# A change to a kernel

A Trainium2 kernel in raw Bass. Each change is traced through the code before it is run; then its result is given, and at the end why.

## The inputs

From the reference program:

~~~python
D_MODEL = 2048
BATCH = 1
SEQ = 256
DEPTH = 2
CHUNK = 64
MIX_WIDTH = D_MODEL
EPS = 1e-6
HEAD_DIM_A = 64
N_HEADS_A = (MIX_WIDTH // 2) // HEAD_DIM_A
N_KV_A = 4
GROUP_A = N_HEADS_A // N_KV_A
WINDOW = 128
WINDOW_CHUNKS = WINDOW // CHUNK
Q_BLOCK = 128
HIST = WINDOW_CHUNKS * CHUNK
KEY_SPAN = Q_BLOCK + HIST
NUM_BUCKETS = 32
MAX_DISTANCE = 128
LRU_WIDTH = MIX_WIDTH // 2
LRU_BLOCKS = 16
LRU_BLOCK_DIM = LRU_WIDTH // LRU_BLOCKS
CONV_WIDTH = 4
LRU_C = 8.0
HEAD_DIM_C = 128
N_HEADS_C = MIX_WIDTH // HEAD_DIM_C
SB_BLOCK = 128
D_FF = 4 * D_MODEL
Q_COLS = N_HEADS_A * HEAD_DIM_A
KV_COLS = N_KV_A * HEAD_DIM_A
OFF_K = Q_COLS
OFF_V = OFF_K + KV_COLS
OFF_X = OFF_V + KV_COLS
OFF_G = OFF_X + LRU_WIDTH
EVEN_IN = OFF_G + LRU_WIDTH
ODD_IN = 3 * MIX_WIDTH
N_EVEN = (DEPTH + 1) // 2
N_ODD = DEPTH // 2
kernel_name = "chunk_causal_hybrid_swa_rglru_stickbreak"
~~~

The reference program's inputs, by name, type and shape:

~~~text
x: float32 [1, 256, 2048]
rel_bias: float32 [32, 16]
norm_mix: float32 [2, 2048]
even_w_in: float32 [1, 2048, 3584]
even_conv_w: float32 [1, 4, 1024]
even_conv_b: float32 [1, 1024]
even_gate_a_w: float32 [1, 16, 64, 64]
even_gate_a_b: float32 [1, 1024]
even_gate_x_w: float32 [1, 16, 64, 64]
even_gate_x_b: float32 [1, 1024]
even_lru_lambda: float32 [1, 1024]
even_sinks: float32 [1, 16]
even_w_out: float32 [1, 2048, 2048]
odd_w_in: float32 [1, 2048, 6144]
odd_w_out: float32 [1, 2048, 2048]
norm_mlp: float32 [2, 2048]
w_up: float32 [2, 2048, 8192]
w_down: float32 [2, 8192, 2048]
final_norm: float32 [2048]
~~~

## The kernel

This version passes the check below. Parts that the changes do not touch are left out, as marked.

~~~python
import math
from contextlib import ExitStack
import numpy as np
import concourse.bass as bass
from concourse import mybir
F32 = mybir.dt.float32
F32R = mybir.dt.float32r
BF16 = mybir.dt.bfloat16
ALU = mybir.AluOpType
ACT = mybir.ActivationFunctionType
AX_X = mybir.AxisListType.X
P = 128
EPS = 1e-6
NEG = -1e30
LRU_C = 8.0
KT = 16
GC = 256
SUB_KT = 4
MIX = 14 * 1024 + 520
# ... lines 20 to 26 stand in the diff
LRU_SIGMOID = (33, 38, 44, 51)
LRU_TANH = (34, 39, 46, 52)
LRU_SQRT = (35, 39, 46, 53)
LRU_SCAN = (36, 39, 47, 53)
LRU_OUT = (45, 51, 54, 56)
LRU_OUT_LO = 2
LRU_LAMBDA = 12
def bucket_ranges(rels, num_buckets=32, max_distance=128):
# ... lines 35 to 37 left out
    for at, rel in enumerate(rels):
# ... lines 39 to 53 left out
def build(nc, x, rel_bias, norm_mix, even_w_in, even_conv_w, even_conv_b, even_gate_a_w, even_gate_a_b,
          even_gate_x_w, even_gate_x_b, even_lru_lambda, even_sinks, even_w_out, odd_w_in, odd_w_out,
          norm_mlp, w_up, w_down, final_norm, out):
    _, S, D = x.shape
    TB = S // P
    NF = D // P
    DFF = w_up.shape[2]
    CHUNKS = DFF // D
    NB, HA = rel_bias.shape
# ... lines 63 to 66 left out
    w_even_in, w_even_out = even_w_in[0], even_w_out[0]
    w_odd_in, w_odd_out = odd_w_in[0], odd_w_out[0]
    EVEN_IN_COLS = [2 * 512, 0, 512, 3 * 512, 4 * 512, 5 * 512, 6 * 512]
# ... lines 70 to 76 left out
    Q_END = Q_MLP1 + 8 * CHUNKS
    ctx = ExitStack()
    with ctx:
        def sb(name, shape, dt=F32):
            return ctx.enter_context(nc.sbuf_tensor(name, shape, dt))
        def sem(name):
            return ctx.enter_context(nc.semaphore(name))
        raw = sb("raw", [P, RAW_SLOTS, SUB_KT, GC])
        w_split = sb("w_split", [P, SPLIT_SLOTS, 2, SUB_KT, GC], F32R)
        w_hi, w_lo = w_split[:, :, 0], w_split[:, :, 1]
# ... lines 87 to 95 left out
        lg = relu_sq[:, 0:6].rearrange("p (b a) s -> p b (a s)", a=2)
        ssq = sb("ssq", [P, S])
        sq_part = sb("sq_part", [P, TB, 4])
        sq_tok = sb("sq_tok", [P, TB])
        std = sb("std", [P, S + TB])
        rstd_all = sb("rstd", [P, S + TB])
        rstd = rstd_all[:, 0:S]
        rstd_tok = rstd_all[:, S:S + TB]
        ident = sb("ident", [P, P])
# ... lines 105 to 110 left out
        psum = ctx.enter_context(nc.psum_tensor("psum", [P, 8, 512], F32))
# ... lines 112 to 126 left out
        relT, start_at = carve(at, [32])
        rel_vec, start_at = carve(start_at, [REL])
        prow, start_at = carve(start_at, [2, P])
        rel_rows, start_at = carve(start_at, [P])
# ... lines 131 to 139 left out
        smx = sb("smx", [P, 8, 8])
# ... lines 141 to 143 left out
        sp, at = carve(at, [2, 384])
# ... lines 145 to 150 left out
        y_tok, at = carve(0, [TB, D])
        g_fin, at = carve(at, [D])
        assert at <= MIX
        rel_dram = nc.dram_tensor("rel_dram", [HA, REL], F32, kind="Internal").ap()
        G_MIX, G_MLP, G_FIN = (0, 16), (32, 48), 64
        C_W, C_B, C_BA, C_BX, C_LAM = 0, 4 * NL, 5 * NL, 6 * NL, 7 * NL
        LAST_NORM = 4
# ... lines 158 to 160 left out
        lo_done = sem("lo_done")
        pe_count = sem("pe_count")
        cross_done = sem("cross_done")
        bank_free = sem("bank_free")
        relu_done = sem("relu_done")
        sq_done = sem("sq_done")
        ff_ready = sem("ff_ready")
# ... lines 168 to 181 stand in the diff
        rel_in = sem("rel_in")
        rel_zero, rel_t = sem("rel_zero"), sem("rel_t")
        rel_out = sem("rel_out")
        bias_in = [sem("bias_in0"), sem("bias_in1")]
        bias_ready = sem("bias_ready")
        out_done = sem("out_done")
        stick_const = sem("stick_const")
        const_done = sem("const_done")
        par_pe = sem("par_pe")
        par_done = sem("par_done")
        lam_act = sem("lam_act")
        dve_seq = sem("dve_seq")
        act_seq = sem("act_seq")
        pool_seq = sem("pool_seq")
        kpad_zero, kpad_done = sem("kpad_zero"), sem("kpad_done")
        v_pe = sem("v_pe")
        v_done = sem("v_done")
# ... lines 199 to 212 stand in the diff
        def order(Q):
            return LATE_ORDERS[Q] if late(Q) else range(8)
        def after_sub(Q, s, wide):
            if isinstance(s, int) and s < 0:
                return 10 * Q
# ... lines 218 to 222 left out
        def after_half(Q, tb):
            return 10 * Q + 8 + 2 * tb
# ... lines 225 to 243 left out
        def rows_512(v):
            return v.rearrange("p (t a) n -> p t (a n)", a=2)
        def load_quad(eng, Q, w, row, col, wide, places=range(8)):
            for s in places:
                slot = s % RAW_SLOTS
                if not (isinstance(Q, int) and 8 * Q + s < RAW_SLOTS):
                    eng.wait_ge(lo_done, 8 * Q + s - RAW_SLOTS + 1)
                if wide:
                    src = w[bass.ds(row + s * 2 * P, 2 * P), bass.ds(col, 2 * GC)]
                    eng.dma_start(rows_512(raw[:, slot]), src.rearrange("(t p) n -> p t n", p=P)).then_inc(raw_in[slot], 16)
                    continue
                g, kq = divmod(order(Q)[s], 4)
                src = w[bass.ds(row + kq * SUB_KT * P, SUB_KT * P), bass.ds(col + g * GC, GC)]
                eng.dma_start(raw[:, slot], src.rearrange("(t p) n -> p t n", p=P)).then_inc(raw_in[slot], 16)
        def split_hi(act, Q, s, wide=False):
            v = s + AHEAD
            slot, rs = v % SPLIT_SLOTS, v % RAW_SLOTS
            act.wait_ge(raw_in[rs], 16 * (2 * Q + v // RAW_SLOTS + 1))
            if not (isinstance(Q, int) and 8 * Q + v < SPLIT_SLOTS):
                act.wait_ge(pe_count, after_sub(Q, v - SPLIT_SLOTS, wide))
            act.activation(w_hi[:, slot], raw[:, rs], ACT.Copy).then_inc(hi_done, 1)
        def split_lo(dve, Q, s):
            v = s + AHEAD
            slot, rs = v % SPLIT_SLOTS, v % RAW_SLOTS
            dve.wait_ge(hi_done, 8 * Q + v + 1)
            dve.tensor_tensor(w_lo[:, slot], raw[:, rs], w_hi[:, slot].bitcast(F32), ALU.subtract).then_inc(lo_done, 1)
        def pe_sub(pe, Q, s, pos, op, ready, base, first, after_wide):
            g, kq = s // 4, s % 4
            slot = pos % SPLIT_SLOTS
            pe.wait_ge(lo_done, 8 * Q + pos + 1)
            if first:
                n = SUB_KT * (kq + 1)
                pe.wait_ge(ready, base + n)
            for j in range(2):
                i = 2 * g + j
                if kq == 0 and not (isinstance(Q, int) and Q == 0):
                    pe.wait_ge(bank_free, 4 * Q - 4 + (2 * j + 2 if g else 0) if after_wide else 4 * Q - 4 + i + 1)
                for kt in range(SUB_KT):
                    k = SUB_KT * kq + kt
                    hi = (psum[:, i, 0:2 * S], w_hi[:, slot, kt, j * P:(j + 1) * P], op[:, k, :])
                    lo = (psum[:, i, 0:S], w_lo[:, slot, kt, j * P:(j + 1) * P], op[:, k, 0:S])
                    for n, (o, l, r) in enumerate((hi, lo) if k % 2 == 0 else (lo, hi)):
                        ins = nc.tensor.matmul(o, l, r, start=(k == 0 and n == 0), stop=(k == KT - 1 and n == 1),
# ... lines 287 to 291 left out
        def pe_sub_wide(pe, Q, s, op, ready, base, first, after_wide):
            slot, pair = s % SPLIT_SLOTS, first % 2
            pe.wait_ge(lo_done, 8 * Q + s + 1)
            if first == 0:
                n = 2 * (s + 1)
                pe.wait_ge(ready, even_out_tiles(n) if isinstance(Q, int) and Q == Q_EVEN_OUT else base + n)
            hi, lo = rows_512(w_hi[:, slot]), rows_512(w_lo[:, slot])
            for tb in range(TB):
                acc = psum[:, 2 * pair + tb]
                if s == 0:
                    pe.wait_ge(bank_free, 4 * Q - 4 + (0 if after_wide else tb + 1))
                for kt in range(2):
                    k = 2 * s + kt
                    xh, xl = op[:, k, tb * P:(tb + 1) * P], op[:, k, S + tb * P:S + (tb + 1) * P]
                    nc.tensor.matmul(acc, xh, hi[:, kt], start=(k == 0), stop=False)
                    nc.tensor.matmul(acc, xh, lo[:, kt], start=False, stop=False)
                    ins = nc.tensor.matmul(acc, xl, hi[:, kt], start=False, stop=(k == KT - 1))
                if s == 7:
                    ins.then_inc(pe_count, 1 + tb)
            if s < 7:
                ins.then_inc(pe_count, 1)
# ... lines 313 to 328 left out
        def turn_pair(pe, bank, k):
            for j in range(2):
                for tb in range(TB):
                    ins = nc.tensor.transpose(psum[:, bank, j * S + tb * P:j * S + (tb + 1) * P],
                                              h[:, tb, (k + j) * P:(k + j + 1) * P], ident[:])
            ins.then_inc(tr_pe, 1)
        def turn_act(act, nrm, bank, k):
            act.wait_ge(tr_pe, 8 * nrm + k // 2 + 1)
            for j in range(2):
                g = norm_cols[nrm] + k + j
                act.activation(hg_op[:, k + j, 0:S], psum[:, bank, j * S:(j + 1) * S], ACT.Copy,
                               scale=pcol[:, 0, g:g + 1]).then_inc(tr_hi, 1)
        def turn_dve(dve, nrm, bank, k):
            dve.wait_ge(tr_hi, KT * nrm + k + 2)
            for j in range(2):
                g = norm_cols[nrm] + k + j
                dve.scalar_tensor_tensor(hg_op[:, k + j, S:2 * S], psum[:, bank, j * S:(j + 1) * S], pcol[:, 0, g:g + 1],
                                         hg_op[:, k + j, 0:S].bitcast(F32), ALU.mult, ALU.subtract).then_inc(hg_ready, 1)
        def turn_hook(nrm, n, Q):
            first = 0 if n == 3 else 1
            def hook(which, eng, s):
# ... lines 350 to 356 left out
        def square_act(act, nrm, n, tb):
            if nrm + n + tb:
                act.wait_ge(sq_done_tok, 8 * nrm + 2 * n + tb)
            act.activation(sq_out, h[:, tb, 4 * P * n:4 * P * (n + 1)], ACT.Square,
                           accum_out=sq_part[:, tb, n:n + 1]).then_inc(sq_done_tok, 1)
        def residual(which, eng, Q, n, nrm):
            cols = bass.ds(4 * P * n, 4 * P)
            for tb in range(TB):
                if which == "dve":
                    eng.wait_ge(pe_count, after_half(Q, tb))
                    eng.tensor_tensor(h[:, tb, cols], h[:, tb, cols], psum[:, 2 * (n % 2) + tb], ALU.add).then_inc(bank_free, 2)
                elif nrm is not None:
                    eng.wait_ge(bank_free, 4 * Q + 2 * tb + 2)
                    if n == 0 and tb == 0:
                        eng.wait_ge(ssq_done, nrm)
                        eng.wait_ge(bank_free, 4 * Q)
                    square_act(eng, nrm, n, tb)
        def hidden(which, eng, Q, W, g, U, n0):
# ... lines 375 to 383 left out
            for i in (2 * g, 2 * g + 1):
                eng.wait_ge(bank_free, 4 * Q + i + 1)
                eng.scalar_tensor_tensor(relu[:, i], total[:, i], 0.0, rstd, ALU.max, ALU.mult).then_inc(relu_done, 1)
# ... lines 387 to 391 left out
        def projected(which, eng, Q, W, g, dst, scale):
# ... lines 393 to 396 left out
            for i in (2 * g, 2 * g + 1):
                eng.wait_ge(bank_free, 4 * Q + i + 1)
                eng.scalar_tensor_tensor(dst(i), total[:, i], scale, rstd, ALU.mult, ALU.mult).then_inc(proj_done, 1)
        def projected_wide(which, eng, Q, o):
            tb = 0 if which == "act" else 1
            v, acc, r = v_tok[:, tb, 4 * P * o:4 * P * (o + 1)], psum[:, 2 * (o % 2) + tb], rstd_tok[:, tb:tb + 1]
            eng.wait_ge(pe_count, after_half(Q, tb))
            eng.wait_ge(rstd_done, 2 + 1)
            if which == "act":
                eng.activation(v, acc, ACT.Copy, scale=r).then_inc(v_done, 1)
            else:
                eng.wait_ge(v_done, o + 1)
                eng.tensor_scalar(v, acc, r, None, ALU.mult).then_inc(bank_free, 4)
        def quad_pe(pe, Q, op, ready, base, after_wide, hook=None):
            for place, s in enumerate(order(Q)):
                pe_sub(pe, Q, s, place, op, ready, base, s < 4, after_wide)
                if hook:
                    hook("pe", pe, place)
        def quad_pe_wide(pe, Q, op, ready, base, nth, after_wide, hook=None):
            for s in range(8):
# ... lines 417 to 422 stand in the diff
                (split_hi if which == "act" else split_lo)(eng, Q, s)
                for g in range(2):
                    if s == places[g]:
                        leave(which, eng, g)
                if hook:
                    hook(which, eng, s)
        def quad_split_wide(which, eng, Q, leave, hook=None, until=8):
            for s in range(8):
                if s < until:
                    if which == "act":
                        split_hi(eng, Q, s, True)
                    else:
                        split_lo(eng, Q, s)
# ... lines 436 to 439 left out
        def norm_sum(dve, n):
            dve.wait_ge(sq_done_tok, 8 * (n + 1))
# ... lines 442 to 444 left out
            for tb in range(TB):
                ins = dve.tensor_scalar(ssq[:, tb * P:(tb + 1) * P], ident[:], sq_tok[:, tb:tb + 1], None, ALU.mult)
            ins.then_inc(ssq_done, 1)
        def norm(which, eng, n):
            if which == "pe":
                eng.wait_ge(ssq_done, n + 1)
                eng.wait_ge(hg_ready, KT * n + 12)
                nc.tensor.matmul(psum[:, 4, 0:S], ones[:], ssq[:], start=True, stop=True)
                for tb in range(TB):
                    ins = nc.tensor.matmul(psum[:, 4, S + tb:S + tb + 1], ssq[:, tb * P:(tb + 1) * P], ones[:, 0:1],
                                           start=True, stop=True)
                ins.then_inc(norm_pe, 1)
            elif which == "dve":
                eng.wait_ge(norm_pe, n + 1)
                eng.tensor_scalar(std[:], psum[:, 4, 0:S + TB], 1.0 / D, EPS, ALU.mult, ALU.add).then_inc(var_done, 1)
                eng.wait_ge(std_done, n + 1)
                eng.reciprocal(rstd_all[:], std[:]).then_inc(rstd_done, 1)
                eng.wait_ge(rstd_done, n + 1)
            elif which == "act":
                eng.wait_ge(var_done, n + 1)
                eng.activation(std[:], std[:], ACT.Sqrt).then_inc(std_done, 1)
        def norm_hook(n):
            place = 5 if n == 0 else 3
            def hook(which, eng, s):
# ... lines 469 to 472 left out
            return hook
        seq = {"act": 0, "dve": 0, "pool": 0}
        seq_sem = {"act": act_seq, "dve": dve_seq, "pool": pool_seq}
        def link(which, eng, *instructions):
            for ins in instructions:
# ... lines 478 to 489 stand in the diff
            sp.dma_start(sinks[:], even_sinks[0].partition_broadcast(P)).then_inc(sink_in, 16)
        def start_act_loads(act):
            act.dma_start(prow[32:64, 0], norm_mlp.rearrange("l (t p) -> (l t) p", p=P)).then_inc(norm_in, 16)
            act.dma_start(prow[64:80, 0], final_norm.rearrange("(t p) -> t p", p=P)).then_inc(norm_in, 16)
            act.wait_ge(rel_zero, 1)
            act.dma_start(rel_rows[0:NB, 0:HA], rel_bias).then_inc(rel_in, 16)
        def start_pool(pool):
            pool.memset(ident[:], 0.0).then_inc(pool_seq, 1)
# ... lines 498 to 500 left out
            pool.affine_select(out=ident[:], in_=ident[:], compare_op=ALU.not_equal, fill=1.0, base=0,
                               pattern=[[-1, P]], channel_multiplier=1).then_inc(const_done, 1)
            pool.affine_select(out=zmask[:], in_=zmask[:], compare_op=ALU.is_ge, fill=0.0, base=0,
                               pattern=[[-1, P]], channel_multiplier=1).then_inc(const_done, 1)
            pool.wait_ge(const_done, CONSTS - 1)
            pool.tensor_copy(ident_b[:], ident[:]).then_inc(const_done, 1)
            pool.wait_ge(rel_t, 1)
            for b, r0, r1 in RANGES:
                pool.tensor_copy(rel_vec[0:HA, r0:r1], relT[0:HA, b:b + 1].to_broadcast([HA, r1 - r0])).then_inc(pool_seq, 1)
            pool.wait_ge(pool_seq, 2 + len(RANGES))
            pool.dma_start(rel_dram, rel_vec[0:HA]).then_inc(rel_out, 16)
# ... lines 512 to 522 left out
        def stick_const_pool(pool):
            pool.wait_ge(ff_ready, KT)
# ... lines 525 to 527 left out
            pool.affine_select(out=ntri, in_=ntri, compare_op=ALU.is_ge, fill=0.0, base=0,
                               pattern=[[-1, P]], channel_multiplier=1).then_inc(stick_const, 1)
        def bias_pool(pool, g):
            if g >= 2:
                pool.wait_ge(swa_lg, 3 * (g - 1))
            pool.wait_ge(rel_out, 16)
            src = bass.AP(rel_dram.tensor, rel_dram.offset + 4 * g * REL, [[1, P], [REL, 4], [1, 2 * P]])
# ... lines 535 to 546 stand in the diff
        def start_pe(pe):
# ... lines 548 to 564 stand in the diff
            x_act_square(act, m)
        def x_dve_lo(dve, m):
            turn_dve(dve, 0, 4 + m % 4, 2 * m)
# ... lines 568 to 575 stand in the diff
            x_act_pair(act, 2)
            x_act_pair(act, 3)
            split_hi(act, 0, 2 - AHEAD)
        def start_dve(dve):
# ... lines 580 to 591 stand in the diff
            split_lo(dve, 0, 2 - AHEAD)
        def lru_par_pe(pe):
            pe.wait_ge(lru_in, 16 * 5)
            pe.wait_ge(hg_ready, KT)
            nc.tensor.transpose(psum[:, 5, 0:8 * NL], prow[0:8 * NL, 1], ident[0:8 * NL, 0:8 * NL]).then_inc(par_pe, 1)
        def lru_par_dve(dve):
            dve.wait_ge(par_pe, 3)
            dve.tensor_copy(pcol[:, 1, 0:8 * NL], psum[:, 5, 0:8 * NL]).then_inc(par_done, 1)
        def lambda_act(act):
            act.wait_ge(par_done, 2)
            act.preload_act_table_set("natural_log_exp_and_others")
            link("act", act, act.activation(lam[:, 0], pcol[:, 1, C_LAM:C_LAM + NL], ACT.Abs))
            link("act", act, act.activation(lam[:, 1], lam[:, 0], ACT.Exp, scale=-1.0))
            act.activation(lam[:, 2], lam[:, 1], ACT.Ln, bias=1.0).then_inc(lam_act, 1)
        def lambda_dve(dve):
# ... lines 607 to 609 left out
            dve.tensor_scalar(half_c, lam[:, 3], LRU_C / 2, None, ALU.mult).then_inc(lam_act, 1)
            dve.tensor_scalar(minus_c, lam[:, 3], -LRU_C, None, ALU.mult).then_inc(lam_act, 1)
        half_c, minus_c = lam[:, 0], lam[:, 1]
        stages = {w: {} for w in ("pe", "act", "dve")}
        def at_key(which, key, fn, *a):
            stages[which].setdefault(key, []).append((fn, a))
        def stage_hook(first_quad, base, Q):
            def hook(which, eng, s):
# ... lines 618 to 620 left out
        def kpad_act(act):
            act.wait_ge(proj_done, 2)
            act.wait_ge(kpad_zero, 2)
            for e in range(2):
                for half in range(2):
                    act.activation(k_pad[64 * half:64 * half + 64, e::2, half, :], kv_t[64 * e:64 * e + 64, 0:2, :],
                                   ACT.Copy).then_inc(kpad_done, 1)
        def v_pe_stage(pe):
            pe.wait_ge(proj_done, 4)
            for m in range(2):
                for tb in range(TB):
                    ins = nc.tensor.transpose(psum[:, 4, tb * 256 + m * P:tb * 256 + (m + 1) * P],
                                              kv_t[:, 2 + m, tb * P:(tb + 1) * P], ident[:])
            ins.then_inc(v_pe, 1)
        def vdup_act(act):
            act.wait_ge(v_pe, 1)
            for c in (0, 64):
                act.activation(vdup.rearrange("p t g c -> p (t g) c")[:, :, c:c + 64],
                               psum[:, 4].rearrange("p (x d) -> p x d", d=64), ACT.Copy).then_inc(vdup_done, 1)
        def before(keys, key):
            return sum(k < key for k in keys)
        def swa_qk_pe(pe, g):
# ... lines 643 to 654 left out
            for c in range(4):
                ins = nc.tensor.matmul(psum[:, 5 + c // 2, (c % 2) * S:(c % 2 + 1) * S], q_t[:, g % 2, c // 2, P:2 * P],
                                       k_pad[:, g, c % 2, :], start=True, stop=True)
            ins.then_inc(swa_qk, 1)
        SHAPES = ((4, P), (2, S), (2, S))
        def part(v, n):
            return v.rearrange("p (c s) -> p c s", c=SHAPES[n][0])
        def swa_bias_dve(dve, g):
# ... lines 663 to 667 left out
            for n, src in enumerate((b[:, :, 0:P], b[:, 0:2, :], b[:, 2:4, :])):
                dve.tensor_tensor(part(lg[:, n], n), part(psum[:, 4 + n], n), src, ALU.add).then_inc(swa_lg, 1)
        def swa_max_dve(dve, g):
            for n, (c0, c1) in enumerate(((0, 4), (4, 6), (6, 8))):
                dve.wait_ge(swa_lg, 3 * g + n + 1)
                ins = dve.tensor_reduce(smx[:, 0, c0:c1], part(lg[:, n], n), AX_X, ALU.max)
                if n < 2:
                    ins.then_inc(dve_seq, 1)
# ... lines 676 to 682 left out
            link("dve", dve, dve.tensor_tensor(rows(1), rows(0), sink, ALU.max))
            link("dve", dve, dve.tensor_scalar(smx[:, 2], smx[:, 1], -1.0, None, ALU.mult))
            dve.tensor_tensor(rows(3), rows(2), sink, ALU.add).then_inc(swa_soft, 1)
        def swa_exp_act(act, g, n):
            act.wait_ge(swa_soft, g + 1)
            for c in range(SHAPES[n][0]):
                p = part(lg[:, n], n)[:, c]
                at = (0, 4, 6)[n] + c
                act.activation(p, p, ACT.Exp, bias=smx[:, 2, at:at + 1],
                               accum_out=smx[:, 4, at:at + 1]).then_inc(swa_exp, 1)
            if n == 2:
                act.activation(smx[:, 5], smx[:, 3], ACT.Exp).then_inc(swa_exp, 1)
        def swa_norm_dve(dve, g):
# ... lines 696 to 711 stand in the diff
                pe.wait_ge(lru_act, 4 * before(LRU_GATES, key))
            for c in range(4):
                nc.tensor.transpose(psum[:, 7, c * P:(c + 1) * P], lg[:, 0, c * P:(c + 1) * P], ident[:])
            for blk in range(2):
                for c in range(4):
                    a = (c % 2) * S + blk * P
                    ins = nc.tensor.transpose(psum[:, 4 + blk, c * P:(c + 1) * P], lg[:, 1 + c // 2, a:a + P], ident[:])
            ins.then_inc(swa_tr, 1)
        def swa_trcopy_act(act, g):
            act.wait_ge(swa_tr, g + 1)
            for n, bank in enumerate((7, 4, 5)):
                act.activation(prob_t[:, n], psum[:, bank], ACT.Copy).then_inc(swa_pt, 1)
# ... lines 724 to 728 left out
        def swa_views(g, half):
            ph = slice(64 * half, 64 * half + 64)
            src = psum[ph, 6:8].rearrange("p b (m e q) -> p e m b q", m=2, e=2)[:, half]
            hi = ff_op[ph, 2 * g:2 * g + 2, 0:S].rearrange("p m (b q) -> p m b q", b=2)
            lo = ff_op[ph, 2 * g:2 * g + 2, S:2 * S].rearrange("p m (b q) -> p m b q", b=2)
            return src, hi, lo
        def swa_out_act(act, g):
            act.wait_ge(swa_av, g + 1)
            for half in range(2):
                src, hi, _ = swa_views(g, half)
                act.activation(hi, src, ACT.Copy).then_inc(swa_hi, 1)
        def swa_out_dve(dve, g):
            dve.wait_ge(swa_hi, 2 * (g + 1))
            for half in range(2):
                src, hi, lo = swa_views(g, half)
                dve.tensor_tensor(lo, src, hi.bitcast(F32), ALU.subtract).then_inc(ff_ready, 1)
        def lru_conv_dve(dve, m, taps):
# ... lines 746 to 751 left out
            for w in taps:
                if w < 3:
                    dve.wait_ge(lru_tap, 6 * m + 2 * (3 - w))
                for t in range(2):
                    ct = 2 * m + t
                    cw = pcol[:, 1, C_W + NL * w + ct:C_W + NL * w + ct + 1]
                    src, acc = xpad[:, t, w:w + S], xc[:, m % 2, t]
                    if w == 3:
                        ins = dve.tensor_scalar(acc, src, cw, pcol[:, 1, C_B + ct:C_B + ct + 1], ALU.mult, ALU.add)
                    else:
                        ins = dve.scalar_tensor_tensor(acc, src, cw, acc, ALU.mult, ALU.add)
                    ins.then_inc(lru_tap if w else lru_xc, 1)
        def lru_gates_pe(pe, m):
# ... lines 765 to 767 left out
            pe.wait_ge(swa_lg, 3 * before([k + SWA_BIAS for k in SWA_FIRST], key))
            pe.wait_ge(swa_pt, 3 * before([k + SWA_TRCOPY for k in SWA_FIRST], key))
            if m:
                pe.wait_ge(lru_act, 4 * m)
            for t in range(2):
                for n in range(2):
                    ins = nc.tensor.matmul(psum[:, 4 + t, n * S:(n + 1) * S], gate_w[:, n, 2 * m + t], xc[:, m % 2, t],
                                           start=True, stop=True)
                ins.then_inc(lru_gate, 1)
# ... lines 777 to 788 left out
        def lru_tanh_act(act, m):
            for t in range(2):
                ct = 2 * m + t
                act.wait_ge(lru_act, 4 * m + 2 * t + 2)
                act.activation(g_s[:, t], gr[:, t], ACT.Tanh, scale=half_c[:, ct:ct + 1]).then_inc(lru_tanh, 1)
                act.activation(g_a[:, t], gr[:, t], ACT.Exp, scale=minus_c[:, ct:ct + 1]).then_inc(lru_a, 1)
        def lru_sqrt_act(act, m):
            act.wait_ge(lru_tanh, 2 * (m + 1))
            act.activation(g_s, g_s, ACT.Sqrt).then_inc(lru_sqrt, 1)
        def lru_in_pool(pool, m):
            pool.wait_ge(bias_ready, 8)
            pool.wait_ge(lru_act, 4 * (m + 1))
            pool.tensor_tensor(gi, gi, xc[:, m % 2], ALU.mult).then_inc(lru_gx, 1)
        def lru_scan_dve(dve, m):
# ... lines 803 to 807 left out
            for t in range(2):
                dve.tensor_tensor_scan(hs[:, 2 * m + t], g_a[:, t], g_s[:, t], 0.0, ALU.mult, ALU.add).then_inc(lru_hs, 1)
# ... lines 810 to 814 left out
        def lru_hi_act(act, m):
            act.wait_ge(lru_y, m + 1)
            n = NL + 2 * m
            act.activation(ff_op[:, n:n + 2, 0:S], gl, ACT.Copy).then_inc(lru_yhi, 1)
        def lru_out_dve(dve, m):
            dve.wait_ge(lru_gelu, m + 1)
            dve.wait_ge(lru_hs, 2 * (m + 1))
            dve.tensor_tensor(gl, gl, hs[:, 2 * m:2 * m + 2], ALU.mult).then_inc(lru_y, 1)
# ... lines 823 to 825 left out
                n = NL + 2 * m + t
                dve.tensor_tensor(ff_op[:, n, S:2 * S], gl[:, t], ff_op[:, n, 0:S].bitcast(F32),
                                  ALU.subtract).then_inc(ff_ready, 1)
        for m, k in ((4, 0), (5, 0), (6, 1), (7, 1)):
            at_key("pe", k, x_pe_pair, m)
# ... lines 831 to 838 stand in the diff
        at_key("pe", 10, v_pe_stage)
        at_key("act", 11, vdup_act)
        for g, k in enumerate(SWA_FIRST):
            at_key("pe", k, swa_qk_pe, g)
            at_key("dve", k + SWA_BIAS, swa_bias_dve, g)
            at_key("dve", k + SWA_MAX, swa_max_dve, g)
            for n in range(3):
                at_key("act", k + SWA_EXP[n], swa_exp_act, g, n)
            at_key("dve", k + SWA_NORM, swa_norm_dve, g)
            at_key("pe", k + SWA_TR, swa_tr_pe, g)
            at_key("act", k + SWA_TRCOPY, swa_trcopy_act, g)
            at_key("pe", k + SWA_AV, swa_av_pe, g)
            at_key("act", k + SWA_OUT, swa_out_act, g)
# ... lines 852 to 865 left out
        def even_in_leave(Q):
            q = Q - Q_EVEN_IN
            def leave(which, eng, g):
                scale = 1.0
# ... lines 870 to 872 left out
                elif q <= 2:
                    scale = 64 ** -0.5
# ... lines 875 to 913 left out
        def softplus_dve(dve, n):
            dve.wait_ge(sb_ln, n + 1)
            s = sp[:, n % 2]
            dve.scalar_tensor_tensor(s, psum[:, 4 + n % 2, 0:384], 0.0, s, ALU.max, ALU.add).then_inc(sb_sp, 1)
# ... lines 918 to 940 left out
        def out_act(act, n):
            act.wait_ge(sb_av, n + 1)
            act.activation(ff_op[:, n, 0:S], psum[:, 6 + n % 2, 0:S], ACT.Copy).then_inc(sb_hi, 1)
# ... lines 944 to 953 left out
        def odd_in_leave(Q):
            o = Q - Q_ODD_IN
            def leave(which, eng, g=None):
                scale = 1.0
# ... lines 958 to 963 left out
                else:
                    scale = P ** -0.5
# ... lines 966 to 971 left out
        def both(*hooks):
            def hook(which, eng, s):
                for f in hooks:
                    f(which, eng, s)
            return hook
        def run_quad(which, eng, Q, w, row, col, op, ready, base, leave, hook=None, after_wide=False):
            if which == "sp":
                load_quad(eng, Q, w, row, col, False, range(RAW_SLOTS, 8) if isinstance(Q, int) and Q == 0 else range(8))
            elif which == "pe":
                quad_pe(eng, Q, op, ready, base, after_wide, hook)
            else:
                quad_split(which, eng, Q, leave, hook)
        def run_quad_wide(which, eng, Q, w, row, col, op, ready, base, leave, nth, hook=None, after_wide=True, until=8):
# ... lines 985 to 991 stand in the diff
            for n, col in enumerate(cols):
                hook = stage_hook(Q0, key0, Q0 + n)
                if n == 0:
                    hook = both(norm_hook(nrm), hook)
                if n == 0 and nrm:
                    hook = both(turn_hook(nrm, 3, Q0 - 1), hook)
                if n < wide:
                    run_quad_wide(which, eng, Q0 + n, w, 0, col, hg_op, hg_ready, KT * nrm, leave_of(Q0 + n), n, hook)
                else:
                    run_quad(which, eng, Q0 + n, w, 0, col, hg_op, hg_ready, KT * nrm, leave_of(Q0 + n), hook,
                             wide > 0 and n == wide)
        def mixer_out(which, eng, w, Q0, base, nrm, first_quad, key0):
            for n in range(4):
                hook = stage_hook(first_quad, key0, Q0 + n)
                if n:
                    hook = both(hook, turn_hook(nrm, n - 1, Q0 + n - 1))
                def leave(which, eng, n=n):
                    residual(which, eng, Q0 + n, n, nrm)
                run_quad_wide(which, eng, Q0 + n, w, 0, 512 * n, ff_op, ff_ready, base, leave, n, hook, n > 0)
        def mlp(which, eng, layer, Q0, W0, A0, nrm):
            wu, wd = w_up[layer], w_down[layer]
            U0 = 4 * CHUNKS * layer
            last_layer = nrm + 1 == LAST_NORM
            def up(c, g, hook=None, after_wide=False):
                Q = Q0 + 8 * c + g
                run_quad(which, eng, Q, wu, 0, D * c + 512 * g, hg_op, hg_ready, KT * nrm,
                         lambda which, eng, grp: hidden(which, eng, Q, W0 + 4 * c + g, grp, U0 + 4 * c + g, 4 * g),
                         hook, after_wide)
# ... lines 1020 to 1026 stand in the diff
            for n in range(4):
                down(0, n)
            with eng.Fori(1, CHUNKS - 1) as c:
                up(c, 0, None, True)
                with eng.Fori(1, 4) as g:
                    up(c, g)
# ... lines 1033 to 1038 left out
            for n in range(4):
                if last_layer:
                    down(c, n, nrm + 1, end_hook, 8 - AHEAD if n == 3 else 8)
                else:
                    down(c, n, nrm + 1, turn_hook(nrm + 1, n - 1, Q0 + 8 * c + 4 + n - 1) if n else None)
        def program(which, eng):
            mixer_in(which, eng, w_even_in, Q_EVEN_IN, EVEN_IN_COLS, even_in_leave, 0, 0, 0)
            mixer_out(which, eng, w_even_out, Q_EVEN_OUT, A_EVEN, 1, Q_EVEN_IN, 0)
            mlp(which, eng, 0, Q_MLP0, W_MLP0, A_MLP0, 1)
            mixer_in(which, eng, w_odd_in, Q_ODD_IN, ODD_IN_COLS, odd_in_leave, 2, ODD, 4)
            mixer_out(which, eng, w_odd_out, Q_ODD_OUT, A_ODD, 3, Q_ODD_IN, ODD)
# ... lines 1050 to 1056 stand in the diff
        def gain_pool(pool):
            pool.wait_ge(ff_ready, A_MLP1)
            pool.dma_start(g_fin, final_norm.partition_broadcast(P)).then_inc(g_in, 16)
# ... lines 1060 to 1105 stand in the diff
            start_sync(sp)
            program("sp", sp)
            end_sync(sp)
        @block.gpsimd
        def _(pool):
# ... lines 1111 to 1156 left out
~~~

## The check

Each version is built for the chip and then run in the instruction-level simulator with its race detector on. The run must end, and the outputs must be finite and agree with the reference within bounds. A version can fail by a data race, a semaphore race, a deadlock, NaN or inf, wrong values, a read of memory that it has not written, or a refusal by the build. The simulator fills memory that was never written with NaN and refuses most reads of bytes that still belong to an earlier tile.

## Change 1, to the kernel above

~~~diff
--- before.py
+++ after.py
@@ -20,7 +20,7 @@
 AHEAD = 3
 RAW_SLOTS = 4
 SPLIT_SLOTS = 4
-SWA_FIRST = (12, 22, 33, 45)
+SWA_FIRST = (13, 23, 33, 45)
 SWA_BIAS, SWA_MAX, SWA_EXP, SWA_NORM, SWA_TR, SWA_TRCOPY, SWA_AV, SWA_OUT = 1, 1, (3, 4, 6), 6, 8, 8, 9, 9
 LRU_CONV = ((29, 29), (33, 33), (37, 38), (42, 42))
 LRU_GATES = (32, 36, 44, 50)
@@ -168,14 +168,14 @@
         ssq_done = sem("ssq_done")
         sq_done_tok = sem("sq_done_tok")
         tr_pe, tr_hi = sem("tr_pe"), sem("tr_hi")
-        g_in, fin_mul, fin_last = sem("g_in"), sem("fin_mul"), sem("fin_last")
+        g_in, fin_mul = sem("g_in"), sem("fin_mul")
         hg_ready = sem("hg_ready")
         norm_pe = sem("norm_pe")
         var_done = sem("var_done")
         std_done = sem("std_done")
         rstd_done = sem("rstd_done")
         proj_done = sem("proj_done")
-        x_in = [sem(f"x_in{i}") for i in range(4)]
+        x_in = [sem(f"x_in{i}") for i in range(5)]
         norm_in, lru_in = sem("norm_in"), sem("lru_in")
         gate_in = sem("gate_in")
         sink_in = sem("sink_in")
@@ -199,14 +199,14 @@
         vdup_done = sem("vdup_done")
         swa_qk, swa_soft, swa_exp, swa_r, swa_p = sem("swa_qk"), sem("swa_soft"), sem("swa_exp"), sem("swa_r"), sem("swa_p")
         swa_tr, swa_pt, swa_av, swa_hi = sem("swa_tr"), sem("swa_pt"), sem("swa_av"), sem("swa_hi")
-        swa_lg = sem("swa_lg")
+        swa_lg, swa_p_last = sem("swa_lg"), sem("swa_p_last")
         lru_xc, lru_gate, lru_act, lru_tanh, lru_a, lru_sqrt, lru_gx = (
             sem("lru_xc"), sem("lru_gate"), sem("lru_act"), sem("lru_tanh"), sem("lru_a"), sem("lru_sqrt"), sem("lru_gx"))
         lru_tap = sem("lru_tap")
         lru_hs, lru_gelu, lru_y, lru_yhi = sem("lru_hs"), sem("lru_gelu"), sem("lru_y"), sem("lru_yhi")
         sb_z, sb_ln, sb_sp, sb_cum, sb_w = sem("sb_z"), sem("sb_ln"), sem("sb_sp"), sem("sb_cum"), sem("sb_w")
         sb_av, sb_hi = sem("sb_av"), sem("sb_hi")
-        y_done = [sem("y_done0"), sem("y_done1")]
+        y_done, y_act = [sem("y_done0"), sem("y_done1")], sem("y_act")
         LATE_ORDERS = {Q_EVEN_IN: (0, 4, 1, 5, 2, 6, 3, 7)}
         def late(Q):
             return isinstance(Q, int) and Q in LATE_ORDERS
@@ -417,6 +417,22 @@
                 pe_sub_wide(pe, Q, s, op, ready, base, nth, after_wide)
                 if hook:
                     hook("pe", pe, s)
+        def quad_pe_last(pe, Q, op, ready, base):
+            for s in range(4):
+                pe_sub_wide(pe, Q, s, op, ready, base, 3, True)
+            for tb in range(TB):
+                acc = psum[:, 2 + tb]
+                for s in range(4, 8):
+                    slot = s % SPLIT_SLOTS
+                    pe.wait_ge(lo_done, 8 * Q + s + 1)
+                    hi, lo = rows_512(w_hi[:, slot]), rows_512(w_lo[:, slot])
+                    for kt in range(2):
+                        k = 2 * s + kt
+                        xh, xl = op[:, k, tb * P:(tb + 1) * P], op[:, k, S + tb * P:S + (tb + 1) * P]
+                        nc.tensor.matmul(acc, xh, hi[:, kt], start=False, stop=False)
+                        nc.tensor.matmul(acc, xh, lo[:, kt], start=False, stop=False)
+                        ins = nc.tensor.matmul(acc, xl, hi[:, kt], start=False, stop=(k == KT - 1))
+                ins.then_inc(pe_count, 4 - 2 * tb)
         def quad_split(which, eng, Q, leave, hook=None):
             places = (6, 7) if late(Q) else (4, 7)
             for s in range(8):
@@ -478,12 +494,13 @@
                 ins.then_inc(seq_sem[which], 1)
                 seq[which] += 1
             eng.wait_ge(seq_sem[which], seq[which])
+        X_COLS = ((0, 256), (256, 512), (512, 1024), (1024, 1536), (1536, D))
         def start_sync(sp):
             sp.dma_start(prow[0:32, 0], norm_mix.rearrange("l (t p) -> (l t) p", p=P)).then_inc(norm_in, 16)
-            for c in range(4):
-                cols = slice(4 * c * P, 4 * (c + 1) * P)
-                sp.dma_start(h[:, :, cols], x[0, :, cols].rearrange("(b p) d -> p b d", p=P)).then_inc(x_in[c], 16)
-                load_quad(sp, 0, w_even_in, 0, EVEN_IN_COLS[0], False, (c,))
+            for c, (a, b) in enumerate(X_COLS):
+                sp.dma_start(h[:, :, a:b], x[0, :, a:b].rearrange("(b p) d -> p b d", p=P)).then_inc(x_in[c], 16)
+                if c:
+                    load_quad(sp, 0, w_even_in, 0, EVEN_IN_COLS[0], False, (c - 1,))
             sp.dma_start(prow[C_W:C_W + 4 * NL, 1], even_conv_w[0].rearrange("w (t p) -> (w t) p", p=P)).then_inc(lru_in, 16)
             for at_row, v in ((C_B, even_conv_b), (C_BA, even_gate_a_b), (C_BX, even_gate_x_b), (C_LAM, even_lru_lambda)):
                 sp.dma_start(prow[at_row:at_row + NL, 1], v[0].rearrange("(t p) -> t p", p=P)).then_inc(lru_in, 16)
@@ -535,12 +552,12 @@
             pool.dma_start(bias[:, g % 2], src).then_inc(bias_in[g % 2], 16)
             pool.wait_ge(bias_in[g % 2], 16 * (g // 2 + 1))
             if g >= 2:
-                pool.wait_ge(swa_p, 3 * (g - 1))
+                pool.wait_ge(swa_p, 2 * (g - 1))
             pool.memset(bias[0:64, g % 2, :, 0:64], NEG).then_inc(bias_ready, 1)
             pool.memset(bias[64:128, g % 2, :, 192:256], NEG).then_inc(bias_ready, 1)
         def x_pe_pair(pe, m):
-            if m % 2 == 0:
-                pe.wait_ge(x_in[m // 2], 16)
+            if m < 2 or m % 2 == 0:
+                pe.wait_ge(x_in[m if m < 2 else 1 + m // 2], 16)
             if m >= 4:
                 pe.wait_ge(hg_ready, 2 * (m - 4) + 2)
             turn_pair(pe, 4 + m % 4, 2 * m)
@@ -548,17 +565,21 @@
             pe.wait_ge(const_done, CONSTS)
             pe.wait_ge(norm_in, 16 * 3)
             nc.tensor.transpose(psum[:, 0, 0:80], prow[0:80, 0], ident[0:80, 0:80]).then_inc(par_pe, 1)
+            x_pe_pair(pe, 0)
+            x_pe_pair(pe, 1)
             pe.wait_ge(rel_in, 16)
-            nc.tensor.transpose(psum[:, 1, 0:NB], rel_rows[0:NB], ident[0:NB, 0:NB]).then_inc(par_pe, 1)
-            for m in range(4):
-                x_pe_pair(pe, m)
+            nc.tensor.transpose(psum[:, 3, 0:NB], rel_rows[0:NB], ident[0:NB, 0:NB]).then_inc(par_pe, 1)
+            x_pe_pair(pe, 2)
+            x_pe_pair(pe, 3)
             pe.wait_ge(par_done, 1)
         def x_act_hi(act, m):
             if m == 0:
                 act.wait_ge(par_done, 1)
             turn_act(act, 0, 4 + m % 4, 2 * m)
         def x_act_square(act, m):
-            act.wait_ge(x_in[m // 2], 16)
+            act.wait_ge(x_in[1 + m // 2], 16)
+            if m < 2:
+                act.wait_ge(x_in[0], 16)
             square_act(act, 0, m // 2, m % 2)
         def x_act_pair(act, m):
             x_act_hi(act, m)
@@ -568,8 +589,8 @@
         def start_act(act):
             act.preload_act_table(ACT.Square)
             x_act_hi(act, 0)
+            x_act_hi(act, 1)
             split_hi(act, 0, 0 - AHEAD)
-            x_act_hi(act, 1)
             split_hi(act, 0, 1 - AHEAD)
             x_act_square(act, 0)
             x_act_square(act, 1)
@@ -580,12 +601,12 @@
             dve.memset(rel_rows[0:NB], 0.0).then_inc(rel_zero, 1)
             dve.wait_ge(par_pe, 1)
             dve.tensor_copy(pcol[:, 0, 0:80], psum[:, 0, 0:80]).then_inc(par_done, 1)
-            dve.wait_ge(par_pe, 2)
-            dve.tensor_copy(relT[0:HA], psum[0:HA, 1, 0:NB]).then_inc(rel_t, 1)
             dve.wait_ge(par_done, 1)
             x_dve_lo(dve, 0)
+            x_dve_lo(dve, 1)
             split_lo(dve, 0, 0 - AHEAD)
-            x_dve_lo(dve, 1)
+            dve.wait_ge(par_pe, 2)
+            dve.tensor_copy(relT[0:HA], psum[0:HA, 3, 0:NB]).then_inc(rel_t, 1)
             split_lo(dve, 0, 1 - AHEAD)
             x_dve_lo(dve, 2)
             x_dve_lo(dve, 3)
@@ -696,16 +717,22 @@
             dve.wait_ge(swa_exp, 9 * (g + 1))
             link("dve", dve, dve.tensor_tensor(smx[:, 6], smx[:, 4], smx[:, 5], ALU.add))
             dve.reciprocal(smx[:, 7], smx[:, 6]).then_inc(swa_r, 1)
+            dve.wait_ge(swa_r, g + 1)
+            swa_scale(dve, 2, swa_p_last)
+        def swa_scale(eng, n, signal):
+            c0, c1 = ((0, 4), (4, 6), (6, 8))[n]
+            p = part(lg[:, n], n)
+            r = smx[:, 7, c0:c1].unsqueeze(2).to_broadcast([P, c1 - c0, SHAPES[n][1]])
+            eng.tensor_tensor(p, p, r, ALU.mult).then_inc(signal, 1)
         def swa_norm_pool(pool, g):
             pool.wait_ge(bias_ready, 2 * min(g + 2, 4))
             pool.wait_ge(swa_r, g + 1)
-            for n, (c0, c1) in enumerate(((0, 4), (4, 6), (6, 8))):
-                p = part(lg[:, n], n)
-                r = smx[:, 7, c0:c1].unsqueeze(2).to_broadcast([P, c1 - c0, SHAPES[n][1]])
-                pool.tensor_tensor(p, p, r, ALU.mult).then_inc(swa_p, 1)
+            swa_scale(pool, 0, swa_p)
+            swa_scale(pool, 1, swa_p)
         def swa_tr_pe(pe, g):
             key = SWA_FIRST[g] + SWA_TR
-            pe.wait_ge(swa_p, 3 * (g + 1))
+            pe.wait_ge(swa_p, 2 * (g + 1))
+            pe.wait_ge(swa_p_last, g + 1)
             if g:
                 pe.wait_ge(ff_ready, even_out_count(("swa", g - 1)))
             if before(LRU_GATES, key):
@@ -831,8 +858,8 @@
         for m in range(4, 8):
             at_key("act", m - 4, x_act_pair, m)
             at_key("dve", m - 4, x_dve_lo, m)
-        at_key("pe", 3, lru_par_pe)
-        at_key("dve", 4, lru_par_dve)
+        at_key("pe", 8, lru_par_pe)
+        at_key("dve", 9, lru_par_dve)
         at_key("act", 9, kpad_act)
         at_key("act", LRU_LAMBDA, lambda_act)
         at_key("dve", LRU_LAMBDA + 2, lambda_dve)
@@ -985,7 +1012,10 @@
             if which == "sp":
                 load_quad(eng, Q, w, row, col, True)
             elif which == "pe":
-                quad_pe_wide(eng, Q, op, ready, base, nth, after_wide, hook)
+                if isinstance(Q, int) and Q == Q_END - 1:
+                    quad_pe_last(eng, Q, op, ready, base)
+                else:
+                    quad_pe_wide(eng, Q, op, ready, base, nth, after_wide, hook)
             else:
                 quad_split_wide(which, eng, Q, leave, hook, until)
         def mixer_in(which, eng, w, Q0, cols, leave_of, nrm, key0, wide):
@@ -1020,7 +1050,7 @@
             def down(c, n, prep=None, hook=None, until=8):
                 Q = Q0 + 8 * c + 4 + n
                 run_quad_wide(which, eng, Q, wd, D * c, 512 * n, ff_op, ff_ready, A0 + KT * c,
-                              lambda which, eng: residual(which, eng, Q, n, prep), n, hook, n > 0, until)
+                              (lambda which, eng: residual(which, eng, Q, n, prep)) if until == 8 else end_leave, n, hook, n > 0, until)
             up(0, 0, both(norm_hook(nrm), turn_hook(nrm, 3, Q0 - 1)), True)
             with eng.Fori(1, 4) as g:
                 up(0, g)
@@ -1050,7 +1080,6 @@
             mlp(which, eng, 1, Q_MLP1, W_MLP1, A_MLP1, 3)
         Q_LAST = Q_END - 4
         LAST_COLS = slice(3 * 512, D)
-        PIECES = ((0, 512), (512, 1024), (1024, 3 * 512), (3 * 512, D))
         def end_hook(which, eng, s):
             if which == "act" and s == 0:
                 eng.preload_act_table(ACT.Sqrt)
@@ -1060,46 +1089,51 @@
             pool.wait_ge(g_in, 16)
             for n in range(3):
                 pool.wait_ge(bank_free, 4 * (Q_LAST + n) + 4)
-                for tb in range(TB):
-                    cols = slice(4 * P * n, 4 * P * (n + 1))
-                    pool.tensor_tensor(y_tok[:, tb, cols], h[:, tb, cols], g_fin[:, cols], ALU.mult).then_inc(fin_mul, 1)
-        def end_scale(which, eng, tb):
-            eng.wait_ge(rstd_done, LAST_NORM + tb + 1)
-            eng.wait_ge(fin_mul, 6)
-            r = rstd_tok[:, tb:tb + 1]
-            for a, b in PIECES:
-                y = y_tok[:, tb, a:b]
-                if b == D:
-                    eng.wait_ge(fin_last, tb + 1)
+                cols = slice(4 * P * n, 4 * P * (n + 1))
+                pool.tensor_tensor(y_tok[:, 1, cols], h[:, 1, cols], g_fin[:, cols], ALU.mult).then_inc(fin_mul, 1)
+        def end_leave(which, eng):
+            for tb in range(TB):
+                v, r = std[:, S + tb:S + tb + 1], rstd_tok[:, tb:tb + 1]
                 if which == "act":
-                    ins = eng.activation(y, y, ACT.Copy, scale=r)
-                else:
-                    ins = eng.tensor_scalar(y, y, r, None, ALU.mult)
-                ins.then_inc(y_done[tb], 1)
+                    eng.wait_ge(bank_free, 4 * Q_END - 4 + 2 * tb + 2)
+                    square_act(eng, LAST_NORM, 3, tb)
+                    eng.wait_ge(var_done, LAST_NORM + tb + 1)
+                    eng.activation(v, v, ACT.Sqrt).then_inc(std_done, 1)
+                    continue
+                eng.wait_ge(pe_count, after_half(Q_END - 1, tb))
+                eng.tensor_tensor(h[:, tb, LAST_COLS], h[:, tb, LAST_COLS], psum[:, 2 + tb], ALU.add).then_inc(bank_free, 2)
+                eng.wait_ge(sq_done_tok, 8 * LAST_NORM + 7 + tb)
+                link("dve", eng, eng.tensor_reduce(sq_tok[:, tb:tb + 1], sq_part[:, tb:tb + 1], AX_X, ALU.add))
+                eng.tensor_scalar(v, sq_tok[:, tb:tb + 1], 1.0 / D, EPS, ALU.mult, ALU.add).then_inc(var_done, 1)
+                eng.wait_ge(std_done, LAST_NORM + tb + 1)
+                eng.reciprocal(r, v).then_inc(rstd_done, 1)
+                eng.wait_ge(rstd_done, LAST_NORM + tb + 1)
+                if tb == 0:
+                    eng.wait_ge(g_in, 16)
+                    eng.wait_ge(bank_free, 4 * Q_END - 2)
+                    for a, b in ((0, 1024), (1024, D)):
+                        eng.scalar_tensor_tensor(y_tok[:, 0, a:b], h[:, 0, a:b], r, g_fin[:, a:b],
+                                                 ALU.mult, ALU.mult).then_inc(y_done[0], 1)
         def end_dve(dve):
-            dve.wait_ge(g_in, 16)
-            for tb in range(TB):
-                dve.wait_ge(bank_free, 4 * Q_END - 4 + 2 * tb + 2)
-                dve.tensor_tensor(y_tok[:, tb, LAST_COLS], h[:, tb, LAST_COLS], g_fin[:, LAST_COLS], ALU.mult).then_inc(fin_last, 1)
-                dve.wait_ge(sq_done_tok, 8 * LAST_NORM + 7 + tb)
-                link("dve", dve, dve.tensor_reduce(sq_tok[:, tb:tb + 1], sq_part[:, tb:tb + 1], AX_X, ALU.add))
-                dve.tensor_scalar(std[:, S + tb:S + tb + 1], sq_tok[:, tb:tb + 1], 1.0 / D, EPS,
-                                  ALU.mult, ALU.add).then_inc(var_done, 1)
-                dve.wait_ge(std_done, LAST_NORM + tb + 1)
-                dve.reciprocal(rstd_tok[:, tb:tb + 1], std[:, S + tb:S + tb + 1]).then_inc(rstd_done, 1)
-            end_scale("dve", dve, 0)
+            r = rstd_tok[:, 1:2]
+            dve.wait_ge(fin_mul, 3)
+            dve.tensor_scalar(y_tok[:, 1, 1024:1536], y_tok[:, 1, 1024:1536], r, None, ALU.mult).then_inc(y_done[1], 1)
+            dve.wait_ge(bank_free, 4 * Q_END)
+            dve.scalar_tensor_tensor(y_tok[:, 1, LAST_COLS], h[:, 1, LAST_COLS], r, g_fin[:, LAST_COLS],
+                                     ALU.mult, ALU.mult).then_inc(y_done[1], 1)
         def end_act(act):
-            for tb in range(TB):
-                act.wait_ge(var_done, LAST_NORM + tb + 1)
-                v = std[:, S + tb:S + tb + 1]
-                act.activation(v, v, ACT.Sqrt).then_inc(std_done, 1)
-            end_scale("act", act, 1)
+            act.wait_ge(rstd_done, LAST_NORM + 2)
+            act.wait_ge(fin_mul, 3)
+            act.activation(y_tok[:, 1, 0:1024], y_tok[:, 1, 0:1024], ACT.Copy, scale=rstd_tok[:, 1:2]).then_inc(y_act, 1)
         def end_sync(sp):
-            for n, (a, b) in enumerate(PIECES):
-                for tb in range(TB):
-                    sp.wait_ge(y_done[tb], n + 1)
-                    sp.dma_start(out[0, tb * P:(tb + 1) * P, a:b], y_tok[:, tb, a:b]).then_inc(out_done, 16)
-            sp.wait_ge(out_done, 16 * TB * len(PIECES))
+            for n, (a, b) in enumerate(((0, 1024), (1024, D))):
+                sp.wait_ge(y_done[0], n + 1)
+                sp.dma_start(out[0, 0:P, a:b], y_tok[:, 0, a:b]).then_inc(out_done, 16)
+            sp.wait_ge(y_act, 1)
+            sp.dma_start(out[0, P:S, 0:1024], y_tok[:, 1, 0:1024]).then_inc(out_done, 16)
+            sp.wait_ge(y_done[1], 2)
+            sp.dma_start(out[0, P:S, 1024:D], y_tok[:, 1, 1024:D]).then_inc(out_done, 16)
+            sp.wait_ge(out_done, 16 * 4)
         block = ctx.enter_context(nc.Block())
         @block.sync
         def _(sp):
~~~

### Trace

1. The diff in order.
 - `SWA_FIRST` 12, 22 becomes 13, 23.
 - `fin_last` goes; `x_in` has five semaphores; `swa_p_last` and `y_act` are new.
 - `quad_pe_last` is new: PSUM banks 2 and 3, `pe_count`.
 - `X_COLS` splits the x load in five.
 - `bias_pool` waits on `swa_p` in units of 2.
 - `x_pe_pair` and `x_act_square` index `x_in` anew.
 - `start_pe`, `start_act` and `start_dve` are reordered; the rel transpose moves from bank 1 to bank 3.
 - `swa_scale` moves part n=2 from GpSimd to VectorE.
 - `lru_par_pe`/`lru_par_dve` move from keys 3/4 to 8/9 (bank 5, `prow`, `pcol`).
 - The last quad uses `quad_pe_last` and `end_leave`; the tail (`gain_pool`, `end_*`) is rewritten over `y_tok`, `std`, `rstd_tok`.

2. `x_in`. Pair m covers columns 256m to 256m+255. m=0 waits `x_in[0]` (0:256), m=1 `x_in[1]` (256:512), m=2 `x_in[2]` (512:1024), m=4 `x_in[3]`, m=6 `x_in[4]`; odd m from 3 up follows its even partner on the PE. Squares of block n=m//2 wait `x_in[1+n]`, and `x_in[0]` too for m<2. Each read column is covered. The loads issue places 0 to 3 for c=1 to 4, so the four raw slots fill as before.

3. Start order, and whether it can cycle. PE: norm transpose (`par_pe` 1), pairs 0 and 1 into banks 4 and 5, then `rel_in`, then rel into bank 3 (`par_pe` 2). DVE: `rel_zero`, `pcol` copy (`par_done` 1), lo 0 and 1, `split_lo` of v=0, then the wait for `par_pe` 2. ACT runs hi 0, hi 1, then split v=0, so `tr_hi` 4 and `hi_done` 1 arrive without anything from rel. `rel_in` needs only `rel_zero`, the first printed DVE step. No cycle.

4. Does a quad-0 matmul hit bank 3 while DVE still copies relT? For Q=0 the `bank_free` wait is skipped. The late order is (0, 4, 1, 5, ...), so place 1 is s=4, g=1, writing banks 2 and 3. It waits `lo_done` >= 0+1+1 = 2. The second increment comes from `split_lo(dve, 0, 1 - AHEAD)`, v=1, which stands after the relT copy on DVE. The Trainium skill calls the VectorE queue strict FIFO and says the next operation does not start until the pipe has emptied. The copy's read is over; bank 0's copy is covered by `par_done` 1.

5. Place 0 waits `hg_ready` 4, given by lo 0 and lo 1; place 2 (s=1) waits 8, given by lo 2 and 3. PE pair 4 at key 0 waits `hg_ready` 2 before reusing bank 4. These counts stand.

6. `lru_par` at keys 8/9. `par_pe` 3 still follows 1 and 2. Bank 5 was last used by pair 5, closed by `hg_ready` KT. The next writer of bank 5 is `swa_qk_pe(0)` at key 13, taking eight places per quad. Does it overtake DVE's read at key 9? Quad 1 place 5 waits `lo_done` 8+5+1 = 14, from v=5, so s=2 on DVE, after the key 9 hook at s=1. Ordered. `lambda_act` at key 12 still waits `par_done` 2, and conv starts at key 29. `prow` lives in the carved MIX area, and what else is laid over it is left out; nothing printed writes there between keys 3 and 8.

7. `SWA_FIRST`. The `before` counts: tr keys 21 and 31 lie below 32, so 0 gates, as 20 and 30 gave. For gates at 32, biases 14 and 24 give 2, trcopy 21 and 31 give 2; both as before. PE key 32 holds `swa_av_pe(1)`, on banks 6 and 7, and gates on 4 and 5 after `swa_pt` 6. The two do not share a bank.

8. Can qk(1) at PE key 23 cycle with DVE's leave at quad 2 place 7? `q_t[:, g % 2]` for group 3 overwrites group 1, so that leave would need qk(1) done, and it already needs the PE's place 7. qk(1) needs group 0's output out of bank 6; ACT's part is at 13+9 = 22, place 6, before the leave. DVE's key for `swa_out_dve` and qk's waits are left out. The printed lines show no cycle: PE av(0) at key 22 precedes key 23, and ACT's copy follows it.

9. `swa_scale`. GpSimd does parts 0 and 1 (`swa_p` 2 per g), DVE part 2 (`swa_p_last` 1 per g). DVE waits `swa_exp` 9(g+1) and then `swa_r` g+1 for its own reciprocal, so `smx[:, 7]` is landed. The parts are separate slices of `lg`. `swa_tr_pe` waits 2(g+1) and g+1. At g=0: 2 and 1; at g=3: 8 and 4. `bias_pool(2)` waits `swa_p` 2, meaning norm 0, which needs `bias_ready` 4 from g=0 and 1; norm 1 needs 6, which g=2 supplies. No cycle. All operands are SBUF fp32, legal for both engines.

10. `quad_pe_last`, Q = `Q_END - 1`. s=0 to 3 through `pe_sub_wide` with first=3: pair 1, banks 2 and 3, `start` at k=0 for each, +1 four times. Then tb=0 adds 4, reaching 10Q+8, and tb=1 adds 2, reaching 10Q+10. `after_half` asks for 10Q+8 and 10Q+10. ACT splits up to v=7 and so needs only subs 0 to 3 finished; slots 0 to 3 then hold v=4 to 7 while tb=1 re-reads them, and with `until` 5 no later split overwrites them. Each k from 8 to 15 is accumulated once per tb, three products, `stop` on the last. The dropped hook, `end_hook`, does nothing for the PE.

11. `end_leave`. DVE tb=0: add, `bank_free` 4Q+2; ACT squares, `sq_done_tok` 32+7 = 39; DVE reduces, `var_done` 5; ACT sqrt, `std_done` 5; DVE reciprocal, `rstd_done` 5, waited. ACT then waits 4Q+4, which DVE gives after its tb=0 products. tb=1 gives 40, 6, 6, 6. Alternation is consistent.

12. Products on `y_tok[:, 0]`: `g_in` 16 lies behind `ff_ready` A_MLP1, so `g_fin` is written and MIX's earlier use has passed on the printed wait; `bank_free` 4·Q_END−2 covers every row-block 0 residual of h.

13. Row block 1: GpSimd writes columns 0:1536 in three steps, each after 4(Q_LAST+n)+4, `fin_mul` 3. ACT scales 0:1024 after `fin_mul` 3 and `rstd_done` 6. DVE scales 1024:1536 and, after `bank_free` 4·Q_END, writes 1536:2048. Disjoint. SP waits `y_done[0]` 1 and 2, `y_act` 1, `y_done[1]` 2; four stores, 64. Nothing still names `fin_last` or `PIECES` in the printed text.

14. Forecast: no fault follows from the printed lines. The riskiest new access is DVE's read of bank 3 ahead of the unguarded quad-0 matmuls, closed by `lo_done` 2 in step 4; next is the last quad's count, closed by 4+4+2 = 10. What remains is the left-out overlay of `prow` and the waits around key 23. A pass is expected.

Verdict before the run: it passes the check (chance of passing: 80 in 100).

### Result

The version passed the check. It also gave the right result on a Trainium2 chip.

## Why change 1 passed

A near version failed with a data race:

~~~text
PsumBankConflict: PSUM bank conflict (core 0): PE WRITE(psum) and the earlier DVE READ(psum) both use PSUM bank 1, partitions 0-31, and nothing orders them: the earlier instruction is DVE instruction #8 and engine PE is only synchronized with DVE instructions through #7.
Prior Instruction I-5534 : DVE TensorCopy wait:S[par_pe]>=2 out=[dt.float32@mix_set+9728:[[14856, 16], [1, 32]]] in=[dt.float32@psum_set+512:[[4096, 16], [1, 32]]]  update:S[rel_t]++1
[cut]
~~~

From that version to this one:

~~~diff
--- before.py
+++ after.py
@@ -569,5 +569,5 @@
             x_pe_pair(pe, 1)
             pe.wait_ge(rel_in, 16)
-            nc.tensor.transpose(psum[:, 1, 0:NB], rel_rows[0:NB], ident[0:NB, 0:NB]).then_inc(par_pe, 1)
+            nc.tensor.transpose(psum[:, 3, 0:NB], rel_rows[0:NB], ident[0:NB, 0:NB]).then_inc(par_pe, 1)
             x_pe_pair(pe, 2)
             x_pe_pair(pe, 3)
@@ -607,5 +607,5 @@
             split_lo(dve, 0, 0 - AHEAD)
             dve.wait_ge(par_pe, 2)
-            dve.tensor_copy(relT[0:HA], psum[0:HA, 1, 0:NB]).then_inc(rel_t, 1)
+            dve.tensor_copy(relT[0:HA], psum[0:HA, 3, 0:NB]).then_inc(rel_t, 1)
             split_lo(dve, 0, 1 - AHEAD)
             x_dve_lo(dve, 2)
~~~

The riskiest place is the relT copy, which now runs on VectorE after `split_lo(dve, 0, 0 - AHEAD)`. Quad 0 skips the `bank_free` wait, so `pe.wait_ge(lo_done, 8 * Q + pos + 1)` is what must order its first matmul into the copy's bank after that copy.

In the near version the rel transpose used bank 1. Place 0 (s=0, g=0) writes banks 0 and 1 after `lo_done` 1 and `hg_ready` 4. Both come from instructions ahead of the copy. Counting in `start_dve`: the memset, the `pcol` copy, four lo operations and the first split make seven. The copy is therefore #8, and the message says PE is synchronized "only ... through #7".

In this version the transpose uses bank 3. Its first matmul is place 1 (s=4, g=1), which waits `lo_done` 2. That increment comes from `split_lo(dve, 0, 1 - AHEAD)`, which stands behind the copy on the VectorE queue; the Trainium skill calls that queue strict FIFO.

The kernel before the change could use bank 1, because there the copy stood ahead of the first split.

The rule is from the message: a PE write and a DVE read of one bank need an order. The Trainium skill adds that two engines accessing one bank and quadrant at the same time raise a hardware error.

The trace in hindsight. The forecast was right. Step 4 decided it: place 1 writes banks 2 and 3, and waits for the increment of the split issued after the relT copy. The near version's message shows that `lo_done` 1 reaches only #7, ahead of the copy; the pass with bank 3 bears out that `lo_done` 2 is the guard.

One part of step 4 is false as worded: "the next operation does not start until the pipe has emptied". The Trainium skill adds that a next operation which is not held starts earlier. Strict FIFO order and the semaphore raised when the later split completes carry the argument.

The other counts hold on recount: `pe_count` 4+4+2 = 10, `sq_done_tok` 39 and 40, `lo_done` 14 at key 13, four stores giving 64.

Step 6 (what overlays `prow`) and step 8 (the leave's need of qk(1), the waits of qk) rested on left-out lines. The pass settles both for this schedule.

To carry over. When a PSUM read is moved later on VectorE, find the first matmul into that bank and check that by then PE has waited, directly or through another engine, for an increment of the read itself or of a compute instruction or drain behind it, above all in a first pass that skips the bank-free wait.
